# A change to a kernel

A Trainium2 kernel in raw Bass. Each change is traced through the code before it is run; then its result is given, and at the end why.

## The inputs

From the reference program:

~~~python
D_MODEL = 1024
BATCH = 1
SEQ = 128
DEPTH = 2
DEC_BATCH = 1
DEC_SEQ = 512
PAST_LEN = 128
GRID_W = 64
CHUNK = 128
D_MIX = D_MODEL
D_GMLP = D_MIX // 2
D_MLSTM = D_MIX - D_GMLP
H_GMLP = 4
H_MLSTM = 4
DH = D_MLSTM // H_MLSTM
CONV_K = 3
N_KEYS = 128
N_EXPERTS = N_KEYS * N_KEYS
PEER_HEADS = 8
PEER_TOPK = 16
D_KEY = 256
D_HALF = D_KEY // 2
N_GATES = 4 * H_MLSTM
D_IN = 2 * D_GMLP + 4 * D_MLSTM + N_GATES
SPLITS = [D_GMLP, 2 * D_GMLP, 2 * D_GMLP + 2 * D_MLSTM, 2 * D_GMLP + 3 * D_MLSTM, 2 * D_GMLP + 4 * D_MLSTM]
EPS = 1e-6
kernel_name = 'hybrid_gmlp_mlstm_peer_diffusion_step'
_drawn_inputs = setup_inputs
def setup_inputs(seed: int = 0) -> dict:
    key = jax.random.key(seed)
    ks = jax.random.split(key, 24)
    nrm = lambda k, shape, s: s * jax.random.normal(k, shape, jnp.float32)
    f_off = jnp.linspace(3.0, 6.0, H_MLSTM)
    z_off = jnp.zeros((H_MLSTM,), jnp.float32)
    gate_off = jnp.stack([z_off, f_off, z_off, f_off])
    return {
        'x_prompt': nrm(ks[0], (BATCH, SEQ, D_MODEL), 1.0),
        'x_sample': nrm(ks[1], (DEC_BATCH, DEC_SEQ, D_MODEL), 1.0),
        'state_C': nrm(ks[2], (DEC_BATCH, DEPTH, 2, H_MLSTM, DH, DH), DH ** -0.5),
        'state_n': nrm(ks[3], (DEC_BATCH, DEPTH, 2, H_MLSTM, DH), 1.0),
        'state_m': nrm(ks[4], (DEC_BATCH, DEPTH, 2, H_MLSTM), 0.5),
        'c': nrm(ks[5], (DEC_BATCH, D_MODEL), 1.0),
        'c_ctx': nrm(ks[6], (D_MODEL,), 1.0),
        'w_mod': nrm(ks[7], (DEPTH, D_MODEL, 6 * D_MODEL), 0.5 * D_MODEL ** -0.5),
        'b_mod': nrm(ks[8], (DEPTH, 6 * D_MODEL), 0.02),
        'w_in': nrm(ks[9], (DEPTH, D_MODEL, D_IN), D_MODEL ** -0.5),
        'b_gate': gate_off[None] + nrm(ks[10], (DEPTH, 4, H_MLSTM), 0.1),
        'conv_w': nrm(ks[11], (DEPTH, CONV_K, CONV_K, 2 * D_MLSTM), 0.3),
        'w_s': nrm(ks[12], (DEPTH, H_GMLP, CHUNK, CHUNK), CHUNK ** -0.5),
        'b_s': 1.0 + nrm(ks[13], (DEPTH, H_GMLP, CHUNK), 0.1),
        'mlstm_norm_w': 1.0 + nrm(ks[14], (DEPTH, D_MLSTM), 0.05),
        'w_out': nrm(ks[15], (DEPTH, D_MIX, D_MODEL), D_MIX ** -0.5),
        'peer_wq': nrm(ks[16], (DEPTH, D_MODEL, PEER_HEADS * D_KEY), D_MODEL ** -0.5),
        'peer_keys': nrm(ks[17], (DEPTH, PEER_HEADS, 2, N_KEYS, D_HALF), D_HALF ** -0.5),
        'peer_u': nrm(ks[18], (DEPTH, N_EXPERTS, D_MODEL), D_MODEL ** -0.5),
        'peer_v': nrm(ks[19], (DEPTH, N_EXPERTS, D_MODEL), 0.5),
        'final_norm_w': 1.0 + nrm(ks[20], (D_MODEL,), 0.05),
    }
def setup_inputs(seed=0):
    import zlib
    import numpy as np
    out = dict(_drawn_inputs(seed))
    spreads = {}
    factors = {'state_C': 4.438, 'state_n': 4.2, 'state_m': 6.365, 'mlstm_norm_w': 4.339}
    for name, (base, spread) in spreads.items():
        noise = np.random.default_rng([zlib.crc32(name.encode()), seed]).standard_normal(out[name].shape)
        drawn = base * np.exp(spread * noise) if base else spread * noise
        out[name] = __import__('jax').numpy.asarray(drawn.astype(out[name].dtype))
    for name, factor in factors.items():
        out[name] = (out[name] * factor).astype(out[name].dtype)
    return out
~~~

## The kernel

This version passes the check below. Parts that the changes do not touch are left out, as marked.

~~~python
from contextlib import ExitStack
import concourse.bass as bass
from concourse import mybir
F32 = mybir.dt.float32
U32 = mybir.dt.uint32
ALU = mybir.AluOpType
ACT = mybir.ActivationFunctionType
AX = mybir.AxisListType
P = 128
D = 1024
KD = D // P
SAMPLE_TILES = 4
TILES = SAMPLE_TILES + 1
CTX = TILES - 1
T = TILES * P
NS = SAMPLE_TILES * P
DEPTH = 2
# ... lines 18 to 21 left out
ROWS = 64
D_G = 512
D_IN = 2 * D_G + 4 * D_G + 4 * HEADS
N_KEYS = 128
N_EXPERTS = N_KEYS * N_KEYS
PH = 8
TOPK = 16
EPS = 1e-6
# ... lines 30 to 32 left out
GATHERED = (3, 4)
XB, XA = 32, 16
X0 = XB + XA
NX = ND - X0
PARTS, SHARES = P // XB, P // XA
MOVED = 2 * P - X0
USLOTS, VSLOTS = 8, 8
OCT = 8
BLOCKS = 6
KEPT = NX // BLOCKS
GW = NX - KEPT
BY_BLOCK = KEPT // OCT
FIRST_AT, NEXT_AT = 0, 24
# ... lines 46 to 51 stand in the diff
HOTS = 3
BY_SCALAR = (4, 3, 4, 3)
HEAVY = (30, 32, 34, 36)
def up_to(n, share):
    return sum(share[m % 4] for m in range(n))
def gathered_done(j):
    begun = HIDDEN + BY_STEP * max(0, min(j, STEADY) - 1)
    steps = range(STEADY, N_KEYS - 1)
    load = lambda s: 2 if s - NEXT_AT in HEAVY else 5
    return begun + (2 * UNITS * TOPK - HIDDEN - BY_STEP * (STEADY - 1)) * sum(load(s) for s in steps if s < j) // sum(load(s) for s in steps)
def rows_before(u, k):
    return u * TOPK + k - HIDDEN
def gathered_op(q):
    p, r = (q + TOPK) // (2 * TOPK), (q + TOPK) % (2 * TOPK)
    if p == 0:
        return "dot", 0, r - TOPK
    if p == UNITS:
        return "add", UNITS - 1, r
    if r == 0 or (r % 2 and r < 2 * TOPK - 1):
        return "dot", p, (r + 1) // 2
# ... lines 72 to 76 left out
    def do(self, ins, sem=None):
        sem = self.own if sem is None else sem
        ins.then_inc(sem, 1)
        self.sent[sem.name] = (sem, self.sent.get(sem.name, (sem, 0))[1] + 1)
        return ins
    def settle(self):
        for name, (sem, n) in self.sent.items():
            if self.settled.get(name) != n:
                self.eng.wait_ge(sem, n)
                self.settled[name] = n
def build(nc, io):
# ... lines 88 to 91 left out
    def sem(name):
        if name not in made:
            made[name] = ctx.enter_context(nc.semaphore(name))
            cleared.append(made[name])
        return made[name]
    with ctx:
        x_res = sb("x_res", [P, TILES, D])
        y_nat = sb("y_nat", [P, TILES, D])
# ... lines 100 to 102 left out
        ident = sb("ident", [P, P])
# ... lines 104 to 114 left out
        m0 = sb("m0", [ROWS, 1])
        stat = sb("stat", [P, 4, 24])
# ... lines 117 to 121 left out
        exp_base = sb("exp_base", [P, 1])
        spare = sb("spare", [P, 2])
        iota_k = sb("iota_k", [P, N_KEYS])
        gate_rows = nc.dram_tensor("gate_rows", (2 * DEPTH, 2 * D), F32, kind="Internal").ap()
# ... lines 126 to 132 stand in the diff
        part_rows = nc.dram_tensor("part_rows", (X0, D), F32, kind="Internal").ap()
        fold = sb("fold", [P, P])
        fold_a = sb("fold_a", [P, X0])
        den = sb("den", [P, 2, HEADS])
        ps = ctx.enter_context(nc.psum_tensor("ps", [P, 8, 512], F32))
# ... lines 138 to 149 left out
        wm_buf = [carve(big, 13312, KD, D), carve(big, 21504, KD, D)]
        wst = carve(mixw.rearrange("p a b -> p (a b)"), 0, HEADS, P)
        normw = mixw[:, 1, :]
        mrow = carve(big, 29696, 2, D // 4)
        grow = carve(big, 30720, 2 * DEPTH, 2 * P)
        h_t = carve(big, 0, KD, T)
        wq = [carve(big, 5120, KD, D), carve(big, 5120 + 8192, KD, D)]
        w_qk, w_v, w_vs = wq[0], carve(big, 13312, KD, D_G), carve(big, 17408, KD, D_G)
        w_u, w_o = carve(big, 21504, KD, D_G), carve(big, 25600, KD, D_G)
        w_out = carve(big, 21504, KD, D)
        y_flat = y_nat.rearrange("p t d -> p (t d)")
# ... lines 161 to 168 left out
        xn = [big[:, 29696 + n * D:29696 + (n + 1) * D] for n in range(2)]
# ... lines 170 to 177 left out
        gate_b = carve(kn_area, 0, 2, D)
# ... lines 179 to 187 left out
        NB_ = len(GATHERED)
# ... lines 189 to 198 left out
        eq_a = y_nat[:, 0:3, :]
        gate_s = [carve(big, 5120 + n * N_KEYS * KEPT, N_KEYS, KEPT) for n in range(2)]
# ... lines 201 to 213 left out
        u_ring = [big[:, 5120 + n * D:5120 + (n + 1) * D] for n in range(USLOTS - 1)] + [big[:, 19456:20480]]
        v_ring = carve(big, 21504, VSLOTS, D)
        acc = big[:, 29696:30720]
        s_cin = sem("condition_loaded")
        v_s = [big[:, 30720:31744], y_nat[:, 2, :]]
        u_s = [y_nat[:, n, :].rearrange("p (k e) -> p k e", e=P) for n in range(2)]
# ... lines 220 to 222 left out
        part_idx = carve(kn_area, 2048, 1, P // PARTS, dt=U32)
        part_gate = carve(kn_area, 2048 + P // PARTS, 1, P // PARTS)
        a_idx = kn_area[:, 2048 + 2 * P // PARTS:2048 + 2 * P // PARTS + XA].bitcast(U32)
        a_gate = kn_area[:, 2048 + 2 * P // PARTS + XA:2048 + 2 * P // PARTS + 2 * XA]
        y_turned = carve(big, 5120, KD, 2 * P)
# ... lines 228 to 233 stand in the diff
        s_const = sem("constants_made")
        s_wm = [sem(f"mod_weights_{n}") for n in range(4)]
        s_wm_used = sem("mod_weights_used")
        s_mod = sem("mod_ready")
# ... lines 238 to 243 left out
        NQ = D // 4
        place = [j % 2 if j < 9 else 1 for j in range(NB)]
        gate_chunks = [6 * l + m for l in range(DEPTH) for m in (2, 5)]
        wmod = io["w_mod"].rearrange("l (k p) (j n) -> l j p k n", p=P, n=D)
        s_gu = [ctx.enter_context(nc.semaphore(f"u_row_{k}")) for k in range(USLOTS)]
        s_gv = [ctx.enter_context(nc.semaphore(f"v_row_{k}")) for k in range(VSLOTS)]
        TAIL = GATHERED + (2, 1, 0)
        for l in range(DEPTH):
            L = slice(l, l + 1)
            first, final = l == 0, l == DEPTH - 1
            mod = mod_t[:, l]
            normed = TILES if first else 0
# ... lines 256 to 260 left out
            s_load = sem("layer_loaded")
            s_w = [sem(f"w_{n}") for n in ("qk", "v", "vs", "u", "o", "out_a", "out_b", "q0", "q1")]
            s_cl = sem("states_loaded")
# ... lines 264 to 270 stand in the diff
            s_rv = sem("norm1_reciprocals")
            s_xn = sem("norm1_rows")
            s_tr = sem("norm1_transposed")
# ... lines 274 to 290 left out
            s_sc = sem("scores")
# ... lines 292 to 345 left out
            def mix_sync(sp):
# ... lines 347 to 353 left out
                if first:
                    mod_weights(0)
                    sp.dma_start(x_res[:, 0:SAMPLE_TILES, :], io["x_sample"].rearrange("a (t p) d -> p (a t) d", p=P)).then_inc(s_in, 16)
                    sp.dma_start(x_res[:, CTX, :], io["x_prompt"].rearrange("a p d -> (a p) d")).then_inc(s_in, 16)
# ... lines 358 to 361 left out
                sp.dma_start(m0[:, :], of("state_m", "a p o -> (a p) o")).then_inc(s_load, 16)
# ... lines 363 to 365 left out
                sp.dma_start(normw, of("mlstm_norm_w", "a n -> a n").broadcast_to([P, D_G])).then_inc(s_load, 16)
# ... lines 367 to 383 left out
                sp.dma_start(gate1_b.rearrange("p c d -> p (c d)"),
                             gate_rows[2 * l:2 * l + 1].broadcast_to([P, 2 * D])).then_inc(s_grl, 16)
# ... lines 386 to 402 left out
                sp.dma_start(wq[0], wpq[:, :, 0:D]).then_inc(s_w[7], 16)
                sp.wait_ge(s_yt, 2 * TILES)
                sp.dma_start(wq[1], wpq[:, :, D:2 * D]).then_inc(s_w[8], 16)
# ... lines 406 to 413 left out
            def mix_tensor(pe):
# ... lines 415 to 450 left out
                for k in range(KD):
                    if k == 0 and first:
                        pe.wait_ge(s_xn, TILES)
# ... lines 454 to 632 left out
            def norm2_scale(act, t, bank, ks, done):
                cnd = 1 if t == CTX else 0
                for k in ks:
                    act.activation(h_t[:, k, t * P:(t + 1) * P], ps[:, bank + k // 4, (k % 4) * P:(k % 4 + 1) * P], ACT.Identity,
                                   bias=mod[:, 24 + k, cnd:cnd + 1], scale=mod[:, 32 + k, cnd:cnd + 1]).then_inc(done, 1)
            def mix_scalar(act):
# ... lines 639 to 657 left out
                for t in range(TILES + 1 if first else 0):
                    if t < TILES:
                        act.wait_ge(s_ms, t + 1)
                        act.activation(stat[:, 0, t:t + 1], stat[:, 0, t:t + 1], ACT.Sqrt).then_inc(s_sq, 1)
                    if t >= 1:
                        act.wait_ge(s_rv, t)
                        act.activation(y_nat[:, t - 1, :], x_res[:, t - 1, :], ACT.Identity, scale=stat[:, 1, t - 1:t]).then_inc(s_xn, 1)
# ... lines 665 to 667 left out
                for k in range(KD):
                    act.wait_ge(s_tr, k + 1)
                    act.activation(h_t[:, k, 0:NS], pair(k % 4)[:, 0:NS], ACT.Identity,
                                   bias=mod[:, k, 0:1], scale=mod[:, KD + k, 0:1]).then_inc(s_ht, 1)
# ... lines 672 to 676 left out
                act.activation(g_wp, g_wp, ACT.Ln, bias=1.0).then_inc(s_sp, 1)
# ... lines 678 to 702 left out
                act.dma_start(p_w.rearrange("p r t -> p (r t)"),
                              minus_m[R * l:R * (l + 1), :].rearrange("(o r) t -> o (r t)", o=1).broadcast_to([P, R * T])).then_inc(s_nm, 16)
# ... lines 705 to 708 left out
                act.activation(g_wp, g_wp, ACT.Exp, scale=-1.0).then_inc(s_rowe, 1)
                act.activation(g_em, g_em, ACT.Exp, scale=-1.0).then_inc(s_rowe, 1)
# ... lines 711 to 732 left out
                act.activation(ms2, ms2, ACT.Sqrt).then_inc(s_r2, 1)
# ... lines 734 to 751 left out
                def prior(t, x):
# ... lines 753 to 755 left out
                    for i in range(2):
                        for d in range(2):
                            r = d * HEADS + 2 * x + i
                            act.activation(hn[x][:, i, d * VA:(d + 1) * VA], ps[:, 4 + i, d * VA:(d + 1) * VA], ACT.Identity,
                                           scale=cols[:, 1, t, r:r + 1]).then_inc(s_wp, 1)
# ... lines 761 to 766 left out
                def norm2_rows(t):
                    act.wait_ge(s_m2, t + 1)
                    act.activation(ss2[:, t:t + 1], ss2[:, t:t + 1], ACT.Sqrt).then_inc(s_q2, 1)
                    act.wait_ge(s_v5, t + 1)
                    act.activation(xn[t % 2], x_res[:, t, :], ACT.Identity, scale=rs2n[:, t:t + 1]).then_inc(s_x2, 1)
                if first:
                    act.wait_ge(s_mod, NB)
                for t in range(TILES):
# ... lines 775 to 781 left out
                    act.activation(ss5[:, 4 * t:4 * t + 4], ss5[:, 4 * t:4 * t + 4], ACT.Sqrt).then_inc(s_r5, 1)
# ... lines 783 to 791 left out
            def mix_pool(pool):
# ... lines 793 to 817 left out
                for n in range(R):
# ... lines 819 to 821 left out
                    pool.tensor_tensor(v, v, cap[:, d:d + 1, :].broadcast_to([P, TILES, P]), ALU.add).then_inc(s_e2, 1)
# ... lines 823 to 837 left out
            def mix_vector(dve):
# ... lines 839 to 850 left out
                if first:
# ... lines 852 to 854 left out
                    dve.wait_ge(s_in, 32)
                for t in range(TILES + 1 if first else 0):
                    if t < TILES:
                        lane.do(dve.tensor_tensor_reduce(out=y_nat[:, t, :], in0=x_res[:, t, :], in1=x_res[:, t, :],
                                                         scale=1.0, scalar=0.0, op0=ALU.mult, op1=ALU.add,
                                                         accum_out=stat[:, 0, t:t + 1]))
                        lane.settle()
                        lane.do(dve.tensor_scalar(stat[:, 0, t:t + 1], stat[:, 0, t:t + 1], 1.0 / D, EPS, ALU.mult, ALU.add), s_ms)
                    if t >= 1:
                        dve.wait_ge(s_sq, t)
# ... lines 865 to 976 left out
                for h in range(HEADS):
                    for d in range(2):
# ... lines 979 to 982 left out
                        dve.tensor_tensor(v, v, cols[:, 0, :, r:r + 1].broadcast_to([P, TILES, P]), ALU.add).then_inc(s_e1, 1)
                    dve.wait_ge(s_sc, h + 1)
                    for d in range(2):
                        r = d * HEADS + h
                        dve.wait_ge(s_e3, 2 * h + d + 1)
                        dve.tensor_tensor(p_w[:, r, :], pair(1)[:, 0:T], p_w[:, r, :], ALU.mult).then_inc(s_p, 1)
# ... lines 989 to 1085 left out
                for t in range(TILES):
# ... lines 1087 to 1091 left out
                    for h in range(HEADS):
                        lane.do(dve.tensor_tensor_reduce(out=junk[h], in0=hm[:, h * DH:(h + 1) * DH], in1=hm[:, h * DH:(h + 1) * DH],
                                                         scale=1.0, scalar=0.0, op0=ALU.mult, op1=ALU.add,
                                                         accum_out=ss5[:, 4 * t + h:4 * t + h + 1]))
# ... lines 1096 to 1147 left out
            s_dot = sem("dots_done")
            s_act = sem("gathered_gelus")
            s_ax = sem("v_rows_added")
            s_qs = sem("rows_then_choices_then_share_sums_stored")
# ... lines 1152 to 1158 stand in the diff
            GROUPS = DENSE * (P // OCT) - SKIPPED
            UNIT = [(i, t, u - ROUNDS[i]) for i, t in enumerate((CTX, G0, CTX, G0)) for u in range(ROUNDS[i], ROUNDS[i + 1])]
            landed = lambda u, k, slots: l * rows_before(UNITS, 0) // slots + rows_before(u, k) // slots + 1
            by_ranks = lambda v: v.rearrange("p (a b) -> p a b", b=TOPK)
            def gate_pair(sp, q, place):
                sp.dma_start(g_s[place], gate_dram[bass.ds(q, 1)].rearrange("a p t -> p (a t)")).then_inc(s_gs[place], 16)
            def stream(sp, j, par):
                e = bass.ds(l * N_KEYS + j, 1)
                return (lambda: sp.dma_start(u_s[par], io["peer_ut"][e].rearrange("a p (k e) -> p (a k) e", e=P)).then_inc(s_us[par], 16),
                        lambda: sp.dma_start(v_s[par], io["peer_v"].rearrange("(e p) d -> e p d", p=P)[e].rearrange("a p d -> p (a d)")).then_inc(s_vs[par], 16))
            with nc.Block() as block:
                @block.sync
                def _(sp):
# ... lines 1172 to 1178 left out
                    def scores_of(j, par, past):
                        sp.wait_ge(s_a, past)
                        stream(sp, j, par)[0]()
                    def values_of(j, par, past):
                        sp.wait_ge(s_g2, past)
                        stream(sp, j, par)[1]()
                    sp.wait_ge(s_nat, NG + 1)
                    sp.dma_start(part_rows[:, :], y_nat[0:X0, 0, :]).then_inc(s_qs, 16)
                    for n in range(NG):
                        sp.dma_start(late_rows[n], y_nat[:, GATHERED[n], :]).then_inc(s_qs, 16)
                    sp.wait_ge(s_qs, 16 * (1 + NG))
                    for t in range(XA):
                        sp.dma_start(y_nat[SHARES * t:SHARES * (t + 1), CTX, :],
                                     part_rows[XB + t:XB + t + 1, :].broadcast_to([SHARES, D])).then_inc(s_qr, 16)
                    for part in range(PARTS):
                        sp.dma_start(y_nat[XB * part:XB * (part + 1), G0, :], part_rows[0:XB, :]).then_inc(s_qr, 16)
                    sp.wait_ge(s_s, 4 * PH)
                    sp.dma_start(gate_b.rearrange("p c d -> p (c d)"),
                                 gate_rows[2 * l + 1:2 * l + 2].broadcast_to([P, 2 * D])).then_inc(s_grl, 16)
                    sp.wait_ge(s_sbe, 2 * PH)
                    sp.dma_start(ctx_scores.rearrange("p (g k) -> p g k", k=P), sc_b[:, 1, :, :]).then_inc(s_qs, 16)
# ... lines 1200 to 1203 left out
                    sp.dma_start(share_idx[:, :], exp_idx[XB:X0, 0, :]).then_inc(s_qs, 16)
                    sp.dma_start(share_gate[:, :], exp_gate[XB:X0, 0, :]).then_inc(s_qs, 16)
                    for part in range(PARTS):
                        at, slots = slice(XB * part, XB * (part + 1)), slice(P // PARTS * part, P // PARTS * (part + 1))
                        sp.dma_start(part_idx[at, 0, :], exp_idx[0:XB, 0, slots]).then_inc(s_qd, 16)
                        sp.dma_start(part_gate[at, 0, :], exp_gate[0:XB, 0, slots]).then_inc(s_qd, 16)
                    sp.wait_ge(s_qs, 16 * (NG + 4))
                    sp.dma_start(a_idx, share_idx.rearrange("t (s r) -> (t s) r", r=XA)).then_inc(s_qd, 16)
                    sp.dma_start(a_gate, share_gate.rearrange("t (s r) -> (t s) r", r=XA)).then_inc(s_qd, 16)
# ... lines 1213 to 1224 left out
                    with sp.Fori(0, N_KEYS // 4 - 1) as m:
# ... lines 1226 to 1230 left out
                    scores_of(N_KEYS - 1, 1, N_KEYS - 2)
                    values_of(N_KEYS - 2, 0, N_KEYS - 3)
                    values_of(N_KEYS - 1, 1, N_KEYS - 2)
                    if not final:
                        next_weights(sp, l + 1)
                        sp.wait_ge(s_wg, (8 if first else 4) * 16)
# ... lines 1237 to 1243 stand in the diff
                @block.tensor
                def _(pe):
                    mix_tensor(pe)
                    def natural_rows(n):
# ... lines 1248 to 1251 left out
                        at = slice(0, X0) if n == NG else slice(GATHERED[n] * P, (GATHERED[n] + 1) * P)
                        for k in range(KD):
                            last = pe.transpose(pair(3)[0:at.stop - at.start, k * P:(k + 1) * P], h_t[:, k, at], ident[:, :])
# ... lines 1255 to 1286 left out
                    pe.wait_ge(s_nat, NG + 1)
                    for g in range(2 * PH + 1):
# ... lines 1289 to 1294 left out
                        if g >= 1:
# ... lines 1296 to 1299 left out
                            for t in range(NG):
# ... lines 1301 to 1305 left out
                    def choices(i):
                        for q, src in enumerate((exp_i1, exp_i2, exp_gate)):
                            last = pe.transpose(ps[:, 6 + i % 2, q * P:(q + 1) * P], src[:, i, :], ident[:, :])
# ... lines 1309 to 1311 left out
                    for n in range(GROUPS):
# ... lines 1313 to 1320 left out
                        for tt in range(OCT):
                            last = pe.matmul(pair(n % 2)[:, tt * P:(tt + 1) * P], hot2[:, n % HOTS, tt, :], hot1[:, n % HOTS, tt, :],
                                             start=True, stop=True)
                        last.then_inc(s_f, 1)
                    def scores(par, u_count, free):
                        pe.wait_ge(s_us[par], u_count)
                        if free is not None:
                            pe.wait_ge(s_ge, free)
                        for k in range(KD):
                            last = pe.matmul(ps[:, 6 + par, 0:NX], u_s[par][:, k, :], h_t[:, k, X0:ND], start=(k == 0), stop=(k == KD - 1))
                        last.then_inc(s_a, 1)
                    def products(par, v_count, ready, first=False, last_step=False):
                        pe.wait_ge(s_vs[par], v_count)
                        pe.wait_ge(s_h, ready)
                        for n in range(2):
                            last = pe.matmul(ps[:, 4 + n, :], h_s[par][:, MOVED:NX], v_s[par][:, n * 512:(n + 1) * 512],
                                             start=first, stop=False, skip_group_check=True)
# ... lines 1338 to 1370 stand in the diff
                    mix_scalar(act)
                    for g in range(2 * PH):
                        act.wait_ge(s_q, g + 1)
# ... lines 1374 to 1379 left out
                        if g in (4, 6):
                            act.wait_ge(s_back, g // 2 - 1)
                            act.activation(y_nat[:, GATHERED[g // 2 - 2], :], pair(3), ACT.Copy).then_inc(s_nat, 1)
                        if g == 8:
                            act.wait_ge(s_back, NG + 1)
                            act.activation(y_nat[0:X0, 0, :], pair(3)[0:X0, :], ACT.Copy).then_inc(s_nat, 1)
                    for g in range(2 * PH + 1):
                        if g < 2 * PH:
                            act.wait_ge(s_q, 2 * PH + g + 1)
                            act.wait_ge(s_s, 2 * PH + g - 1)
                            act.activation(q_r[:, g % 2, 0:NG * P], ps[:, g % 2, 0:NG * P], ACT.Copy).then_inc(s_qe, 1)
                        if g >= 1:
                            act.wait_ge(s_s, 2 * PH + g)
                            act.activation(sc_b[:, :, g - 1, :], ps[:, 6 + (g - 1) % 2, 0:NG * P].rearrange("p (t k) -> p t k", k=P), ACT.Copy).then_inc(s_sbe, 1)
# ... lines 1394 to 1400 left out
                    def evacuate(n):
# ... lines 1402 to 1405 left out
                        act.activation(gate_s[b % 2][:, :, OCT * g:OCT * (g + 1)], pair(n % 2).rearrange("p (t j) -> p j t", j=P),
                                       ACT.Copy).then_inc(s_fe, 1)
                    choices(0)
                    for n in range(GROUPS):
# ... lines 1410 to 1413 left out
                        for tt in range(BY_SCALAR[n % 4]):
                            t = 2 * P + OCT * g + tt
                            act.activation(hot1[:, n % HOTS, tt, :], hot1[:, n % HOTS, tt, :], ACT.Identity,
                                           scale=choice_t[:, i % 2, t:t + 1]).then_inc(s_am, 1)
# ... lines 1418 to 1421 left out
                    def gelu(j, par):
# ... lines 1423 to 1425 left out
                        act.activation(gelu_s[par], ps[:, 6 + par, 0:NX], ACT.Gelu_apprx_tanh).then_inc(s_ge, 1)
                    for j in range(N_KEYS):
# ... lines 1428 to 1436 left out
                            act.activation(exp_gate[:, CTX:TILES, :], gate_x4, ACT.Exp).then_inc(s_e7, 1)
                        for q in range(gathered_done(j), gathered_done(j + 1)):
                            kind, u, k = gathered_op(q)
# ... lines 1440 to 1476 stand in the diff
                    lane = Lane(dve, own6)
                    def first_max(h, top, src):
                        for g, x, t in ((2 * h + x, x, t) for x in range(2) for t in range(top.shape[1])):
# ... lines 1480 to 1531 left out
                    def compare(u, eq, ranks):
                        s, half, x = u // 4, u // 2 % 2, u % 2
                        lane.do(dve.tensor_tensor(by_ranks(eq[:, u % 3, :]),
                                                  ranks[x][:, s, half * 64:half * 64 + 64].unsqueeze(2).broadcast_to([P, 64, TOPK]),
                                                  iota16[:, :].unsqueeze(1).broadcast_to([P, 64, TOPK]), ALU.is_equal), s_eq)
# ... lines 1537 to 1543 left out
                    def shift(t0, t1, gate_x):
                        v = by_head(exp_gate[:, t0:t1, :])
                        lane.do(dve.tensor_tensor(by_head(gate_x), v, v[:, :, 0:1].broadcast_to([P, (t1 - t0) * PH, TOPK]), ALU.subtract), s_b7)
                    def softmax(t0, t1, count):
                        v = by_head(exp_gate[:, t0:t1, :])
                        sm = stat.rearrange("p a b -> p (a b)")[:, t0 * PH:t1 * PH]
# ... lines 1550 to 1554 left out
                        lane.do(dve.tensor_tensor(v, v, sm.unsqueeze(2).broadcast_to([P, (t1 - t0) * PH, TOPK]), ALU.mult))
                        lane.settle()
                    def expert_rows(tile, flat):
                        lane.do(dve.scalar_tensor_tensor(out=flat, in0=exp_i1[:, tile, :], scalar=float(N_KEYS), in1=exp_i2[:, tile, :],
                                                         op0=ALU.mult, op1=ALU.add))
# ... lines 1560 to 1565 stand in the diff
                        at = slice(XB * part, XB * (part + 1))
                        lane.do(dve.tensor_copy(fold[at, 0:XB], ident[at, at]))
                    lane.do(dve.memset(fold_a[:, 0:XB], 0.0))
                    lane.do(dve.tensor_reduce(fold_a[:, XB:X0], ident.rearrange("p (t s) -> p t s", s=SHARES), AX.X, ALU.add))
# ... lines 1570 to 1588 left out
                    dve.wait_ge(s_qs, 16 * (1 + NG))
# ... lines 1590 to 1597 left out
                    def keys_of_slots(rank, x, keys, eq, dst, h0, h1):
                        v = keys.rearrange("p t (h x) a -> p (t h) x a", x=2)
                        n = (h1 - h0) * TOPK
                        for a in range(TOPK):
                            lane.do(dve.scalar_tensor_tensor(
                                out=eq[:, 0:n * TOPK].rearrange("p (h k a) -> p h k a", k=TOPK, a=TOPK)[:, :, :, a],
                                in0=rank[:, 0, h0 * TOPK:h1 * TOPK].rearrange("p (h k) -> p h k", k=TOPK), scalar=float(a),
                                in1=v[:, h0:h1, x, a:a + 1].broadcast_to([P, h1 - h0, TOPK]), op0=ALU.is_equal, op1=ALU.mult))
# ... lines 1606 to 1631 left out
                    def weigh(j, par, past):
# ... lines 1633 to 1637 left out
                        dve.tensor_tensor(by_block(h_s[par]), by_block(gelu_s[par]),
                                          g_s[j // 2 % 2].rearrange("p (b s t) -> p b s t", s=2, t=KEPT)[:, :, par, :], ALU.mult)
                        dve.tensor_tensor(h_s[par][:, GW:NX], gelu_s[par][:, GW:NX], gate_s[1][:, j, :], ALU.mult).then_inc(s_h, 1)
                    dve.wait_ge(s_sbe, 2 * PH + 1)
                    dve.wait_ge(s_f, GROUPS)
                    dve.wait_ge(s_qd, 16 * (2 * PARTS + 2))
# ... lines 1644 to 1646 left out
                    def dot(u, k):
                        tile, at = UNIT[u][1], k % USLOTS
                        dve.wait_ge(s_gu[at], 16 * landed(u, k, USLOTS))
                        dve.tensor_tensor_reduce(out=u_ring[at], in0=u_ring[at], in1=y_nat[:, tile, :],
                                                 scale=1.0, scalar=0.0, op0=ALU.mult, op1=ALU.add,
                                                 accum_out=act_c[:, k:k + 1]).then_inc(s_dot, 1)
                    def gathered_weights(u):
                        i, tile, h = UNIT[u]
# ... lines 1655 to 1660 left out
                    def add(u, k):
                        dve.wait_ge(s_gv[k % VSLOTS], 16 * landed(u, k, VSLOTS))
                        dve.wait_ge(s_ax, UNIT[u][0] + 1 + rows_before(u, k))
                        dve.scalar_tensor_tensor(out=acc, in0=v_ring[:, k % VSLOTS, :], scalar=wact[:, k:k + 1], in1=acc,
                                                 op0=ALU.mult, op1=ALU.add).then_inc(s_ax, 1)
                    def mean_square(t, unused):
                        lane.settle()
                        lane.do(dve.tensor_tensor_reduce(out=unused, in0=x_res[:, t, :], in1=x_res[:, t, :], scale=1.0, scalar=0.0,
                                                         op0=ALU.mult, op1=ALU.add, accum_out=stat[:, 0, t:t + 1]))
                        lane.settle()
                        lane.do(dve.tensor_scalar(stat[:, 0, t:t + 1], stat[:, 0, t:t + 1], 1.0 / D, EPS, ALU.mult, ALU.add), s_ms)
                    def root(n):
# ... lines 1673 to 1682 stand in the diff
                    def choose_first(s):
                        if s < PH - 2:
                            first_half(s + 2, top_4, index_4, src_4(s + 2), dst_4)
                            second_half(s + 2, top_4, index_4, dst_4)
# ... lines 1687 to 1719 left out
                    def begin(i):
                        if i >= 2:
                            softmax(GATHERED[i - 2], GATHERED[i - 2] + 1, i)
                        lane.settle()
                        dve.memset(acc, 0.0).then_inc(s_ax, 1)
# ... lines 1725 to 1731 stand in the diff
                        lane.settle()
                        lane.do(dve.tensor_tensor(x_res[:, tile, :], x_res[:, tile, :], acc, ALU.add))
                        mean_square(tile, acc)
                    def weights_of(u):
                        if u in ROUNDS:
                            i = ROUNDS.index(u)
# ... lines 1738 to 1741 left out
                    def gather(j):
                        for q in range(gathered_done(j), gathered_done(j + 1)):
                            kind, u, k = gathered_op(q)
                            if kind == "dot":
                                if k == 0 and u:
                                    weights_of(u - 1)
                                if (u, k) == (0, HIDDEN):
                                    dve.wait_ge(s_qr, 16 * (XA + PARTS))
                                for n in range(2):
                                    if (u, k) == (ROUNDS[n + 2], 0):
                                        dve.wait_ge(s_qr, 16 * (XA + PARTS + n + 1))
                                dot(u, k)
                            elif u or k >= HIDDEN:
                                if k == 0 and u == UNITS - 1:
                                    weights_of(u)
                                add(u, k)
                    dve.wait_ge(s_grl, 32)
                    for j in range(N_KEYS):
                        weigh(j, j % 2, j - 1 if j >= 2 else None)
# ... lines 1761 to 1790 stand in the diff
                    mix_pool(pool)
                    def pairs(h, top, cand):
                        n = cand.shape[1]
                        one, two = top[:, :, 2 * h, :], top[:, :, 2 * h + 1, :]
                        pool.tensor_tensor(cand[:, :, h, 0:16], one[:, :, 0:1].broadcast_to([P, n, 16]), two, ALU.add).then_inc(s_cd, 1)
                        pool.tensor_tensor(cand[:, :, h, 16:72].rearrange("p t (a b) -> p t a b", b=8),
                                           one[:, :, 1:8].unsqueeze(3).broadcast_to([P, n, 7, 8]),
                                           two[:, :, 0:8].unsqueeze(2).broadcast_to([P, n, 7, 8]), ALU.add).then_inc(s_cd, 1)
                        pool.tensor_tensor(cand[:, :, h, 72:80], one[:, :, 8:16], two[:, :, 0:1].broadcast_to([P, n, 8]), ALU.add).then_inc(s_cd, 1)
                    def keys_of_ranks(u, count, eq, top_if):
# ... lines 1801 to 1804 left out
                        pool.tensor_tensor(v, v, key.unsqueeze(2).broadcast_to([P, 4, TOPK, TOPK]), ALU.mult).then_inc(s_pm, 1)
# ... lines 1806 to 1811 left out
                    for n in range(GROUPS):
# ... lines 1813 to 1818 left out
                        pool.tensor_tensor(rest, rest, choice_t[:, i % 2, 2 * P + OCT * g + some:2 * P + OCT * (g + 1)].unsqueeze(2)
                                           .broadcast_to([P, OCT - some, N_KEYS]), ALU.mult).then_inc(s_oh2, 1)
                    def rows_at(u, k):
                        i, tile, h = UNIT[u]
# ... lines 1823 to 1825 left out
                        return part_idx[:, 0, at] if i == 1 else exp_idx[:, GATHERED[i - 2], at]
                    def u_row(n):
# ... lines 1828 to 1830 left out
                        pool.indirect_dma_start(
                            out=u_ring[k % USLOTS], out_offset=None, in_=io["peer_u"][:, :],
                            in_offset=bass.IndirectOffsetOnAxis(ap=rows_at(u, k), axis=0),
                        ).then_inc(s_gu[k % USLOTS], 16)
                    def v_row(n):
                        u, k = (n + HIDDEN) // TOPK, (n + HIDDEN) % TOPK
                        if n >= VSLOTS:
                            past = n - VSLOTS
                            pool.wait_ge(s_ax, UNIT[(past + HIDDEN) // TOPK][0] + 1 + past + 1)
# ... lines 1840 to 1843 left out
                    pool.wait_ge(s_qd, 16 * (2 * PARTS + 2))
# ... lines 1845 to 1849 left out
                    for q in range(HIDDEN, 2 * TOPK * UNITS):
                        kind, u, k = gathered_op(q)
# ... lines 1852 to 1858 left out
                        if kind == "dot" and n + USLOTS < rows_before(UNITS, 0):
                            for i in (2, 3):
                                if n + USLOTS == rows_before(ROUNDS[i], 0):
                                    pool.wait_ge(s_rk, i)
                            u_row(n + USLOTS)
                        if kind == "dot" and u == 0 and (n + 1) % (XA // VSLOTS) == 0:
# ... lines 1865 to 1870 stand in the diff
            with nc.Block() as block:
                @block.gpsimd
                def _(pool):
                    for s in quarter[0]:
# ... lines 1875 to 1931 left out
~~~

## The check

Each version is built for the chip and then run in the instruction-level simulator with its race detector on. The run must end, and the outputs must be finite and agree with the reference within bounds. A version can fail by a data race, a semaphore race, a deadlock, NaN or inf, wrong values, a read of memory that it has not written, or a refusal by the build. The simulator fills memory that was never written with NaN and refuses most reads of bytes that still belong to an earlier tile.

## Change 1, to the kernel above

~~~diff
--- before.py
+++ after.py
@@ -46,6 +46,7 @@
 SLOTS = 80
 HIDDEN = TOPK - P // SHARES
 BUNITS = P // PARTS // TOPK
+FOLD_AT = (7, 14)
 ROUNDS = (0, 1, 1 + BUNITS, 1 + BUNITS + PH, 1 + BUNITS + 2 * PH)
 UNITS = ROUNDS[-1]
 STEADY, BY_STEP = 18, 4
@@ -126,7 +127,6 @@
         gate_dram = nc.dram_tensor("expert_gates", (N_KEYS // 2, P, 2 * GW), F32, kind="Internal").ap()
         late_rows = nc.dram_tensor("late_rows", (2, P, D), F32, kind="Internal").ap()
         ctx_scores = nc.dram_tensor("context_scores", (P, 2 * D), F32, kind="Internal").ap()
-        part_sums = nc.dram_tensor("part_sums", (2, P, D), F32, kind="Internal").ap()
         share_idx = nc.dram_tensor("share_experts", (XA, P), U32, kind="Internal").ap()
         share_gate = nc.dram_tensor("share_gates", (XA, P), F32, kind="Internal").ap()
         minus_m = nc.dram_tensor("minus_m_rows", (DEPTH * R, T), F32, kind="Internal").ap()
@@ -228,6 +228,8 @@
         fw = wgate_flat
         act_c = kn_area[:, 2432:2432 + TOPK]
         wact = kn_area[:, 2448:2448 + TOPK]
+        def turned(n, a, b):
+            return ps[:, n // 2, n % 2 * 2 * P + a:n % 2 * 2 * P + b]
         def pair(q):
             return ps[:, 2 * q:2 * q + 2, :].rearrange("p a b -> p (a b)")
         s_in = sem("inputs_loaded")
@@ -264,7 +266,8 @@
             s_grl = sem("gate_rows_loaded")
             s_key = sem("keys_loaded")
             s_fin = sem("dense_sums_ready")
-            s_fm = sem("share_then_part_sums_gated")
+            s_fm = sem("share_then_part_sums_in_place")
+            s_fo = sem("share_then_part_sums_folded")
             s_out = sem("outputs_stored")
             s_ms = sem("norm1_mean_squares")
             s_sq = sem("norm1_roots")
@@ -1152,7 +1155,12 @@
             s_qd = sem("part_choices_spread")
             s_qr = sem("rows_put_in_place")
             s_csl = sem("context_scores_back")
-            s_yc = sem("turned_sums_copied")
+            s_yc = sem("turned_sums_copied_by_scalar")
+            s_yd = sem("turned_sums_copied_by_vector")
+            s_xa = sem("dense_sums_added")
+            s_ss = sem("dense_squares_summed")
+            s_xr = sem("gathered_rows_scaled")
+            s_xg = sem("gathered_rows_weighted")
             NG = len(GATHERED)
             G0 = GATHERED[0]
             SKIPPED = X0 // OCT
@@ -1237,7 +1245,10 @@
                     else:
                         sp.dma_start(fw, io["final_norm_w"].broadcast_to([P, D])).then_inc(s_in, 16)
                         for n, t in enumerate(TAIL):
-                            sp.wait_ge(s_xn, normed + n + 1)
+                            if t in GATHERED:
+                                sp.wait_ge(s_xg, n + 1)
+                            else:
+                                sp.wait_ge(s_xn, n - NG + 1)
                             dst = io["y_prompt"][0] if t == CTX else io["y_sample"][0, t * P:(t + 1) * P, :]
                             sp.dma_start(dst, y_nat[:, t, :]).then_inc(s_out, 16)
                         sp.wait_ge(s_out, 16 * TILES)
@@ -1338,33 +1349,40 @@
                         if last_step:
                             last.then_inc(s_fin, 1)
                         for n in range(KD):
-                            last = pe.matmul(ps[:, n // 2, n % 2 * MOVED:(n % 2 + 1) * MOVED], v_s[par][:, n * P:(n + 1) * P],
+                            last = pe.matmul(turned(n, X0, 2 * P), v_s[par][:, n * P:(n + 1) * P],
                                              h_s[par][:, 0:MOVED], start=first and n % 2 == 0, stop=False, skip_group_check=True)
                         if last_step:
                             last.then_inc(s_fin, 1)
                         else:
                             last.then_inc(s_g2, 1)
+                    def folded(i):
+                        pe.wait_ge(s_fm, i + 1)
+                        for n in range(KD):
+                            last = pe.matmul(turned(n, 0, X0), y_nat[:, UNIT[ROUNDS[i]][1], n * P:(n + 1) * P], (fold_a, fold)[i][:, 0:X0],
+                                             start=False, stop=False, skip_group_check=True)
+                        last.then_inc(s_fo, 1)
                     pe.wait_ge(s_fe, GROUPS)
                     scores(0, 16, None)
                     scores(1, 16, None)
                     products(0, 16, 1, first=True)
-                    with pe.Fori(0, N_KEYS // 2 - 1) as m:
-                        scores(0, 16 * (m + 2), 2 * m + 1)
-                        products(1, 16 * (m + 1), 2 * m + 2)
-                        scores(1, 16 * (m + 2), 2 * m + 2)
-                        products(0, 16 * (m + 2), 2 * m + 3)
+                    for i, (m0, m1) in enumerate(((0, FOLD_AT[0]), FOLD_AT, (FOLD_AT[1], N_KEYS // 2 - 1))):
+                        with pe.Fori(m0, m1) as m:
+                            scores(0, 16 * (m + 2), 2 * m + 1)
+                            products(1, 16 * (m + 1), 2 * m + 2)
+                            scores(1, 16 * (m + 2), 2 * m + 2)
+                            products(0, 16 * (m + 2), 2 * m + 3)
+                        if i < 2:
+                            folded(i)
                     products(1, 16 * (N_KEYS // 2), N_KEYS, last_step=True)
-                    pe.wait_ge(s_qr, 16 * (XA + PARTS + 4))
-                    for n in range(2):
-                        pe.matmul(ps[:, 6 + n, :], fold[:, :], u_ring[7][:, n * 512:(n + 1) * 512], start=True, stop=False, skip_group_check=True)
-                    for n in range(2):
-                        pe.matmul(ps[0:X0, 6 + n, :], fold_a[:, :], u_ring[6][:, n * 512:(n + 1) * 512], start=False, stop=False, skip_group_check=True)
-                    pe.wait_ge(s_yc, 5)
                     for n in range(KD):
-                        last = pe.matmul(pair(0)[:, n * P:(n + 1) * P], y_turned[:, n, P:2 * P], ident[:, :], start=True, stop=True)
+                        if n < 4:
+                            pe.wait_ge(s_yc, n + 1)
+                        if n == 4:
+                            pe.wait_ge(s_yd, 1)
+                        last = pe.matmul(pair(3)[:, n * P:(n + 1) * P], y_turned[:, n, P:2 * P], ident[:, :], start=True, stop=True)
                     last.then_inc(s_fin, 1)
                     for n in range(KD):
-                        last = pe.matmul(pair(3)[:, n * P:(n + 1) * P], y_turned[:, n, 0:P], ident[:, :], start=False, stop=True, skip_group_check=True)
+                        last = pe.matmul(pair(0)[:, n * P:(n + 1) * P], y_turned[:, n, 0:P], ident[:, :], start=True, stop=True)
                     last.then_inc(s_fin, 1)
                 @block.scalar
                 def _(act):
@@ -1440,37 +1458,33 @@
                             if kind == "dot" and k == TOPK - 1:
                                 act.wait_ge(s_dot, rows_before(u + 1, 0))
                                 act.activation(act_c, act_c, ACT.Gelu_apprx_tanh).then_inc(s_act, 1)
-                                if u == UNITS - 1:
-                                    act.wait_ge(s_qr, 16 * (XA + PARTS + 2))
-                                    for n in range(2):
-                                        act.dma_start(u_ring[6 + n], part_sums[n]).then_inc(s_qr, 16)
                             for n in range(2):
-                                if (kind, u, k) == ("dot", ROUNDS[n + 1] + 1, 6):
-                                    act.wait_ge(s_fm, n + 1)
-                                    act.dma_start(part_sums[n], y_nat[:, UNIT[ROUNDS[n]][1], :]).then_inc(s_qs, 16)
                                 if (kind, u, k) == ("dot", ROUNDS[n + 1] + 1, 13):
-                                    act.wait_ge(s_qs, 16 * (NG + 5 + n))
+                                    act.wait_ge(s_fo, n + 1)
                                     act.wait_ge(s_qr, 16 * (XA + PARTS + n))
                                     act.dma_start(y_nat[:, UNIT[ROUNDS[n]][1], :], late_rows[n]).then_inc(s_qr, 16)
-                    def norm_root(n):
+                    def norm_root(n, **bias):
                         v = stat[:, 0, TAIL[n]:TAIL[n] + 1]
-                        act.wait_ge(s_ms, normed + n + 1)
-                        act.activation(v, v, ACT.Sqrt).then_inc(s_sq, 1)
-                    def norm_rows(n):
+                        act.activation(v, v, ACT.Sqrt, **bias).then_inc(s_sq, 1)
+                    def gathered_rows(n):
                         t = TAIL[n]
                         act.wait_ge(s_rv, normed + n + 1)
-                        act.activation(y_nat[:, t, :], x_res[:, t, :], ACT.Identity, scale=stat[:, 1, t:t + 1]).then_inc(s_xn, 1)
-                    for n in range(NG):
-                        norm_root(n)
+                        act.activation(y_nat[:, t, :], x_res[:, t, :], ACT.Identity, scale=stat[:, 1, t:t + 1]).then_inc(s_xr, 1)
+                    act.wait_ge(s_ms, normed + 1)
+                    norm_root(0)
+                    gathered_rows(0)
+                    act.wait_ge(s_ms, normed + 2)
+                    norm_root(1)
                     act.wait_ge(s_fin, 2)
                     for n in range(4):
-                        act.activation(y_turned[:, n, X0:2 * P], ps[:, n // 2, n % 2 * MOVED:(n % 2 + 1) * MOVED], ACT.Identity,
-                                       scale=mod[:, 40 + n, 0:1]).then_inc(s_yc, 1)
-                    for n in range(TILES):
-                        if n >= NG:
-                            norm_root(n)
-                        if not final:
-                            norm_rows(n)
+                        act.activation(y_turned[:, n, :], turned(n, 0, 2 * P), ACT.Identity, scale=mod[:, 40 + n, 0:1]).then_inc(s_yc, 1)
+                    gathered_rows(1)
+                    for n in range(NG, TILES):
+                        t = TAIL[n]
+                        act.wait_ge(s_xa, n - NG + 1)
+                        act.activation(y_nat[:, t, :], x_res[:, t, :], ACT.Square, scale=1.0 / 32, accum_out=stat[:, 0, t:t + 1]).then_inc(s_ss, 1)
+                        act.wait_ge(s_ss, n - NG + 1)
+                        norm_root(n, bias=spare[:, 0:1])
                 @block.vector
                 def _(dve):
                     mix_vector(dve)
@@ -1560,6 +1574,7 @@
                         lane.settle()
                         lane.do(dve.tensor_scalar(exp_idx[:, tile, :], flat, exp_base[:, 0:1], None, ALU.add), s_rk)
                     lane.do(dve.tensor_scalar(exp_base[:, :], exp_base[:, :], float(N_EXPERTS), None, ALU.add))
+                    lane.do(dve.memset(spare[:, 0:1], EPS))
                     lane.do(dve.memset(fold[:, :], 0.0))
                     lane.settle()
                     for part in range(PARTS):
@@ -1673,10 +1688,13 @@
                         t = TAIL[n]
                         dve.wait_ge(s_sq, normed + n + 1)
                         lane.do(dve.reciprocal(stat[:, 1, t:t + 1], stat[:, 0, t:t + 1]), s_rv)
+                    def dense_rows(t):
+                        lane.settle()
                         if final:
-                            lane.settle()
                             lane.do(dve.scalar_tensor_tensor(out=y_nat[:, t, :], in0=x_res[:, t, :], scalar=stat[:, 1, t:t + 1],
                                                              in1=fw, op0=ALU.mult, op1=ALU.mult), s_xn)
+                        else:
+                            lane.do(dve.tensor_scalar(y_nat[:, t, :], x_res[:, t, :], stat[:, 1, t:t + 1], None, ALU.mult), s_xn)
                     def resolve_keys(part, tile):
                         rank, x, dst = ((rowf_4, 0, exp_i1), (colf_4, 1, exp_i2))[part // 2]
                         keys_of_slots(rank, x, keys_4, eq_4, dst[:, tile, :], 4 * (part % 2), 4 * (part % 2) + 4)
@@ -1725,7 +1743,7 @@
                     def gathered_sums(i):
                         dve.wait_ge(s_ax, i + 1 + rows_before(ROUNDS[i + 1], 0))
                         if i < 2:
-                            lane.do(dve.tensor_tensor(y_nat[:, UNIT[ROUNDS[i]][1], :], acc, gate_b[:, 0, :], ALU.mult), s_fm)
+                            lane.do(dve.tensor_copy(y_nat[:, UNIT[ROUNDS[i]][1], :], acc), s_fm)
                             return
                         tile = GATHERED[i - 2]
                         lane.do(dve.tensor_tensor(acc, acc, gate_b[:, 1 if tile == CTX else 0, :], ALU.mult))
@@ -1761,30 +1779,27 @@
                         choose_first(j - FIRST_AT)
                         gather(j)
                         choose_next(j - NEXT_AT)
+                    root(0)
                     gathered_sums(3)
                     dve.wait_ge(s_dot, rows_before(UNITS, 0))
-                    lane.do(dve.memset(y_turned[:, :, 0:X0], 0.0))
+                    dve.wait_ge(s_fin, 1)
+                    lane.do(dve.tensor_tensor(u_ring[4], pair(2), gate_b[:, 0, :], ALU.mult))
+                    dve.wait_ge(s_fin, 2)
+                    dve.tensor_tensor(y_turned[:, 4:8, :].rearrange("p (b n) t -> p b n t", n=2),
+                                      ps[:, 2:4, :].rearrange("p b (n t) -> p b n t", n=2),
+                                      mod[:, 44:48, 0:1].rearrange("p (b n) c -> p b n c", n=2).broadcast_to([P, 2, 2, 2 * P]),
+                                      ALU.mult).then_inc(s_yd, 1)
+                    root(1)
+                    lane.settle()
+                    lane.do(dve.tensor_tensor(x_res[:, 2, :], x_res[:, 2, :], u_ring[4], ALU.add), s_xa)
+                    for n, t in ((3, 1), (4, 0)):
+                        dve.wait_ge(s_fin, n)
+                        lane.do(dve.tensor_tensor(x_res[:, t, :], x_res[:, t, :], pair(3 if t else 0), ALU.add), s_xa)
                     if final:
                         dve.wait_ge(s_in, 16)
-                    dve.wait_ge(s_fin, 1)
-                    lane.do(dve.tensor_tensor(u_ring[4], pair(2), gate_b[:, 0, :], ALU.mult))
-                    lane.settle()
-                    lane.do(dve.tensor_tensor(x_res[:, 2, :], x_res[:, 2, :], u_ring[4], ALU.add))
-                    dve.wait_ge(s_fin, 2)
-                    lane.settle()
-                    dve.tensor_tensor(y_turned[:, 4:8, X0:2 * P].rearrange("p (b n) t -> p b n t", n=2),
-                                      ps[:, 2:4, 0:2 * MOVED].rearrange("p b (n t) -> p b n t", t=MOVED),
-                                      mod[:, 44:48, 0:1].rearrange("p (b n) c -> p b n c", n=2).broadcast_to([P, 2, 2, MOVED]),
-                                      ALU.mult).then_inc(s_yc, 1)
-                    for n in range(NG):
+                    for n in range(NG, TILES):
                         root(n)
-                    mean_square(2, y_nat[:, 2, :])
-                    for n, t in ((3, 1), (4, 0)):
-                        dve.wait_ge(s_fin, n)
-                        lane.do(dve.tensor_tensor(x_res[:, t, :], x_res[:, t, :], pair(0 if t else 3), ALU.add))
-                        mean_square(t, y_nat[:, t, :])
-                        root(n - 1)
-                    root(TILES - 1)
+                        dense_rows(TAIL[n])
                     lane.settle()
                 @block.gpsimd
                 def _(pool):
@@ -1865,6 +1880,11 @@
                             v_row(n // (XA // VSLOTS))
                         if kind == "add" and 0 <= n and n + VSLOTS < rows_before(UNITS, 0):
                             v_row(n + VSLOTS)
+                    if final:
+                        pool.wait_ge(s_in, 16)
+                        for n, t in enumerate(GATHERED):
+                            pool.wait_ge(s_xr, n + 1)
+                            pool.tensor_tensor(y_nat[:, t, :], y_nat[:, t, :], fw, ALU.mult).then_inc(s_xg, 1)
             if final:
                 break
             quarter = [cleared[n::4] for n in range(4)]
~~~

### Trace

1. Hunks in order.
- `FOLD_AT = (7, 14)` is new.
- `part_sums` in DRAM goes.
- `turned(n, a, b)` gives bank n//2, half n%2, 256 columns per half.
- `s_fm` is renamed and `s_fo` added; then `s_yc`, `s_yd`, `s_xa`, `s_ss`, `s_xr`, `s_xg`.
- SP output waits now use `s_xg` for tiles 3 and 4, `s_xn` from 1 for the others.
- PE: the turned products move to columns 48:256 of each half, `folded(i)` fills 0:48, the loop is split in three, and the two tail transposes swap pairs.
- ACT: the `part_sums` DMAs go; the tail order changes; Square with `accum_out` is added.
- DVE: `spare[:, 0:1]` is set to EPS; `dense_rows` is added; `gathered_sums` copies; the tail is reordered.
- Pool: multiplies tiles 3 and 4 by `fw` in the last layer.

2. Constants. SHARES = 8, so HIDDEN = 16 - 16 = 0. BUNITS = 2, ROUNDS = (0, 1, 3, 11, 19), UNITS = 19. With X0 = 48, MOVED = 208, and 48 + 208 = 256 fills one half. `FOLD_AT` gives loops (0,7), (7,14), (14,63), the same 63 trips as before. The local `m0` of the PE function hides the SBUF tensor `m0` only there; the printed uses of that tensor sit in `mix_sync`.

3. Does `folded` deadlock? After m = 6, PE has issued scores up to 15 and products up to 14, so DVE can reach step 15. `gathered_done(j)` is 4(j-1) up to 18. The sum of round 0 is due at `dot(2, 0)`, q = 48, in step 13 (the body of `weights_of` is partly left out; the old ACT wait at dot (2, 6) agrees). After m = 13, scores reach 29. `dot(4, 0)` is q = 112, where done(26) = 108 and done(27) = 113, hence step 26. Both values of `s_fm` come in time. ACT waits `s_fo` at q = 73 (step 19) and q = 137 (step 31), after scores that follow the folds. No cycle.

4. Are the bits right for `folded`, with `start=False`? In the first products, even n has `start=first and n % 2 == 0`, which clears the whole 2 KiB bank's bits (the Trainium skill, PSUM page). Columns 0:48 and 256:304 are then unwritten, so `folded(0)` overwrites there and `folded(1)` adds. `fold_a` holds zeros in 0:32 and share sums in 32:48; `fold[:, 0:48]` has its identity blocks in 0:32. Values close: the gate formerly applied by `gate_b` is now applied by `mod[:, 40 + n]` at evacuation.

5. Is `y_nat[:, CTX]` reloaded under the fold's read? ACT issues `late_rows[n]` after `act.wait_ge(s_fo, n + 1)`, incremented by the eighth matmul, and matmuls complete in order. Closed.

6. PSUM at the tail. ACT reads banks 0 and 1, DVE banks 2 and 3, both after `s_fin` 2. PE writes pair(3), banks 6 and 7, whose last gelu preceded `s_h` 128. PE writes pair(0) only after `s_yc` 4. DVE reads pair(3) at `s_fin` 3 and pair(0) at 4. No shared bank.

7. `y_turned` occupies big 5120:7168, that is `u_ring[0]` and `u_ring[1]`. ACT has waited `s_dot` for all 304 rows in its loop, and DVE does so at `dve.wait_ge(s_dot, rows_before(UNITS, 0))`. `u_ring[4]` is separate. Closed.

8. Handshakes at the tail. DVE `root(0)` needs `s_sq` normed + 1 from ACT, which needs `s_ms` normed + 1 from round 2 in the loop. ACT `norm_root(1)` needs `s_ms` normed + 2 from `gathered_sums(3)`. Then `s_fin` 2, `s_yc`, `s_yd`, `s_fin` 3 and 4, `s_xa` 1 to 3, `s_ss` 1 to 3, `s_sq` normed + 3 to normed + 5. No cycle. The Square scratch in `y_nat[:, t, :]` is finished before `s_sq`, so `dense_rows` may overwrite it. Scale 1/32 squared is 1/1024, the mean.

9. Same-engine dependence in `dense_rows`. `root(n)` ends with `lane.do(dve.reciprocal(stat[:, 1, t:t + 1], ...), s_rv)`; the next DVE operation reads `stat[:, 1, t:t + 1]` as a scalar. Does `lane.settle()` in between wait for the reciprocal? `settle` issues `wait_ge(sem, n)` with n counted by `self.sent.get(sem.name, (sem, 0))[1] + 1`, so from zero for this lane. The lane is built in this function, `lane = Lane(dve, own6)`; its constructor is left out, but its call carries no base count.

10. What is `s_rv` in the first layer? Norm1 there raises it to 5: ACT waits `s_rv` at t = 1..5 in `mix_scalar`, and the tail uses `normed + n + 1` with normed = 5, so it is not cleared in between. The tail values are therefore 6 for `root(0)`, 7 for `root(1)`, 8 for `root(2)`. After `root(2)` the lane has counted 3, and `settle` emits `wait_ge(s_rv, 3)`. The semaphore already stands at 7, so the wait passes at once. For `root(3)` and `root(4)` it waits for 4 and 5, also already met.

11. Does another semaphore cover the reciprocal? It increments only `s_rv`. The other entry settled, `s_xa`, comes from earlier operations. `s_xn` comes from `dense_rows`, which for TAIL[2] has not yet run. Nothing orders the reciprocal of `stat[:, 1, 2]` before the `tensor_scalar` that reads it. The Trainium skill (VectorE, the DRAIN) states that a [P,1] statistic used as the next op's scalar is read stale without a semaphore.

12. Why was the old code safe? It settled after `root` only under `if final`, where normed = 0 and the lane's count equals the semaphore. In the first layer the consumer was ACT's `norm_rows`, waiting `s_rv` at `normed + n + 1`. The new `else` branch moves that consumer onto DVE in the layer where the counts differ by 5.

13. Remaining places. Pool's multiply waits `s_in` 16 and `s_xr`; SP waits `s_xg`; closed. `spare[:, 0:1]`: any other users of `spare` would be in the lines left out, so nothing is claimed there.

14. Weighing. Folding, banks and waits hold. The unordered read of `stat[:, 1, t]` after its reciprocal occurs in the first layer on every schedule, three times, before wrong numbers could be compared. The race detector is expected to report this first; on a chip, stale scalars would be the likely consequence. The residual doubt is the unseen `Lane` constructor.

Verdict before the run: it fails with a data race (chance of passing: 8 in 100).

### Result

The version failed with a data race.

~~~text
RaceCondition: Single-core race (core 0)
READ(stat) without proper synchronization with prior op WRITE(stat) which is DVE instruction #2605, but this READ is only synchronized with DVE instructions through #2604.
Prior Instruction I-8499 : DVE Reciprocal wait:S[norm1_roots]>=8 out=[dt.float32@stat_set+26:[[96, 128], [1, 1]]] in=[dt.float32@stat_set+2:[[96, 128], [1, 1]]]  update:S[norm1_reciprocals]++1
Current Instruction I-8502 : DVE TensorScalarPtr wait:S[dense_sums_added]>=3 out=[dt.float32@y_nat_set+2048:[[5120, 128], [1, 1024]]] in=[dt.float32@x_res_set+2048:[[5120, 128], [1, 1024]], dt.float32@stat_set+26:[[96, 128], [1, 1]]] op0=AluOpType.mult reverse0=False op1=AluOpType.bypass reverse1=False apply_transpose=False is_tensor_scalar_addr=False is_scalar_tensor_tensor=False is_tensor_tensor_scan=False negate_second_output=False  update:S[norm1_rows]++1
~~~

## Trying a fix

Steps 10 and 11 found it: `stat_set+26` is `stat[:, 1, 2]`, `norm1_reciprocals` is `s_rv`, due at 8 after the reciprocal with `norm1_roots` >= 8. A repair must start the lane's counts at `normed`; `s_ms` and `s_xn` share the slip, so seeding covers all three.

~~~diff
--- before.py
+++ after.py
@@ -1490,4 +1490,7 @@
                     mix_vector(dve)
                     lane = Lane(dve, own6)
+                    if first:
+                        for carried in (s_ms, s_rv, s_xn):
+                            lane.sent[carried.name] = (carried, normed)
                     def first_max(h, top, src):
                         for g, x, t in ((2 * h + x, x, t) for x in range(2) for t in range(top.shape[1])):
~~~

With the seed, `settle` in `dense_rows` waits for `s_rv` at 8, 9 and 10, each reached only by its own reciprocal. The first settle waits for 5 on three semaphores that norm1 has already raised, so no cycle arises, and the last layer is unchanged. What remains is doubt about the unseen constructor, other users of `spare`, and a later race or wrong value that the first failure hid. Chance of passing: 77 in 100.

The patched version passed the check.

The simulator run confirms that the seeded counts remove the race, and the check found no later fault behind it; the patched version was not run on a chip. The patch cures the fault and keeps the whole change. The first waits for 5 ask only for counts that norm1 itself supplies. The later settles also wait for the preceding `dense_rows` through `s_xn`, which the read of `stat` does not need. The words "must start the lane's counts at `normed`" were too strict: an explicit `dve.wait_ge(s_rv, normed + n + 1)` between the reciprocal and its reader would order the read as well. The seeding of `s_ms` and `s_xn` was not tested apart from that of `s_rv`. The constructor of `Lane` stayed unseen.

## Why change 1 failed

The deciding rule is that a later DVE instruction which reads what an earlier one wrote needs a wait that cannot pass before the producer has completed, or an explicit drain between the two. It comes from the message and from the Trainium skill's VectorE page, which measured a stale [P,1] scalar with a `tensor_reduce` producer; a chip may well be harmed here too. Before the change, the first layer's reader was ACT, behind `act.wait_ge(s_rv, normed + n + 1)`.

The trace in hindsight. The forecast before the run was right, and by the reported cause. Step 10 decided it, with step 9 supplying how `settle` counts and step 11 excluding other ordering; these three hold.

Step 9 rested on the left-out `Lane` constructor; the failure, and the pass once the counts were seeded, agree with a count from zero. Step 3 leaned on the partly left-out `weights_of`, and step 13 left `spare` open. Step 12 is false where it says that the old code settled after `root` only under `if final`: `mean_square(2, y_nat[:, 2, :])` came after `root(0)` and `root(1)` and begins with `lane.settle()` in both layers. That does not alter the cause, since in the first layer no DVE operation of the old tail read the reciprocals. The pass of the patched version supports the folding, bank and handshake steps in the simulator only.

To carry over. When a consumer moves from another engine onto the producer's engine, compare the count its helper wait uses with the semaphore's real value there, including increments made earlier by a different helper object in the same layer.
